# A change to a kernel

A Trainium2 kernel in Tile for eight cores. Each change is traced through the code before it is run; then its result is given, and at the end why.

## The inputs

From the reference program:

~~~python
D_MODEL = 1024
BATCH = 1
SEQ = 512
DEPTH = 2
GRID_W = 64
CTX_LEN = 256
EPS = 1e-6
D_BRANCH = D_MODEL // 2
N_BRANCH = 3
HEAD_DIM = 64
ATT_HEADS = D_BRANCH // HEAD_DIM
ATT_KV_HEADS = ATT_HEADS // 4
WINDOW = 128
ATT_BLOCK = 128
ROPE_BASE = 10000.0
HG_DK = 128
HG_HEADS = D_BRANCH // HG_DK
HG_DV = D_BRANCH // HG_HEADS
HG_CHUNK = 64
MLP_CHUNK = 128
MLP_GROUP_DIM = 128
MLP_GROUPS = D_BRANCH // MLP_GROUP_DIM
D_FF = -(-8 * D_MODEL // (3 * 256)) * 256
IN_SPLITS = (ATT_HEADS * HEAD_DIM, ATT_KV_HEADS * HEAD_DIM, ATT_KV_HEADS * HEAD_DIM,
             D_BRANCH, D_BRANCH, D_BRANCH, D_BRANCH, D_BRANCH,
             D_BRANCH, D_BRANCH, N_BRANCH * D_MODEL)
D_IN = sum(IN_SPLITS)
kernel_name = "hybrid_gated_parallel_dit_block"
_drawn_inputs = setup_float32
def setup_float32(seed: int = 0) -> dict:
    key = jax.random.key(0)
    ks = jax.random.split(key, 24)
    nrm = lambda k, shape, s: jax.random.normal(k, shape, jnp.float32) * s
    D = D_MODEL
    return {
        'x': nrm(ks[0], (BATCH, SEQ, D), 1.0),
        'c': nrm(ks[1], (BATCH, D), 1.0),
        'ctx': nrm(ks[2], (BATCH, CTX_LEN, D), 1.0),
        'c_ctx': nrm(ks[3], (D,), 1.0),
        'w_ada': nrm(ks[4], (DEPTH, D, 6 * D), 0.5 * D ** -0.5),
        'b_ada': nrm(ks[5], (DEPTH, 6 * D), 0.02),
        'norm1_g': 1.0 + nrm(ks[6], (DEPTH, D), 0.02),
        'norm2_g': 1.0 + nrm(ks[7], (DEPTH, D), 0.02),
        'w_in': nrm(ks[8], (DEPTH, D, D_IN), D ** -0.5),
        'attn_sink': nrm(ks[9], (DEPTH, ATT_HEADS), 1.0),
        'hg_lb_logits': nrm(ks[10], (DEPTH, 2, D_BRANCH), 1.0),
        'hg_norm_g': 1.0 + nrm(ks[11], (DEPTH, D_BRANCH), 0.02),
        'mlp_v_norm_g': 1.0 + nrm(ks[12], (DEPTH, D_BRANCH), 0.02),
        'mlp_v_norm_b': nrm(ks[13], (DEPTH, D_BRANCH), 0.02),
        'mlp_ws': nrm(ks[14], (DEPTH, MLP_GROUPS, MLP_CHUNK, MLP_CHUNK), MLP_CHUNK ** -0.5),
        'mlp_bs': 1.0 + nrm(ks[15], (DEPTH, MLP_GROUPS, MLP_CHUNK), 0.02),
        'w_branch': nrm(ks[16], (DEPTH, N_BRANCH, D_BRANCH, D), D_BRANCH ** -0.5),
        'w_out': nrm(ks[17], (DEPTH, D, D), D ** -0.5),
        'w_ffn_gate': nrm(ks[18], (DEPTH, D, D_FF), D ** -0.5),
        'w_ffn_up': nrm(ks[19], (DEPTH, D, D_FF), D ** -0.5),
        'w_ffn_down': nrm(ks[20], (DEPTH, D_FF, D), D_FF ** -0.5),
        'final_norm_g': 1.0 + nrm(ks[21], (D,), 0.02),
    }
def setup_float32(seed=0):
    import zlib
    import numpy as np
    out = dict(_drawn_inputs(seed))
    spreads = {}
    factors = {'ctx': 3.551,
     'norm1_g': 5.764,
     'norm2_g': 6.793,
     'attn_sink': 8.0,
     'hg_lb_logits': 8.0,
     'hg_norm_g': 8.0,
     'mlp_v_norm_g': 8.0,
     'mlp_v_norm_b': 8.0,
     'mlp_bs': 8.0,
     'final_norm_g': 2.743}
    for name, (base, spread) in spreads.items():
        noise = np.random.default_rng([zlib.crc32(name.encode()), seed]).standard_normal(out[name].shape)
        drawn = base * np.exp(spread * noise) if base else spread * noise
        out[name] = __import__('jax').numpy.asarray(drawn.astype(out[name].dtype))
    for name, factor in factors.items():
        out[name] = (out[name] * factor).astype(out[name].dtype)
    return out
def setup_inputs():
    return {k: jnp.asarray(v).astype(jnp.bfloat16) for k, v in setup_float32(0).items()}
~~~

## The kernel

This version passes the check below. Parts that the changes do not touch are left out, as marked.

~~~python
import numpy as np
import ml_dtypes
import concourse.bass as bass
from concourse import mybir
BF = mybir.dt.bfloat16
F32 = mybir.dt.float32
ALU = mybir.AluOpType
ACT = mybir.ActivationFunctionType
AX = mybir.AxisListType
G8 = [list(range(8))]
ALL = ("core_a", "core_b", "hbm")
EPS = 1e-6
# ... lines 13 to 26 left out
def _consts():
# ... lines 28 to 49 left out
        lev.append(np.concatenate(blocks, axis=1))
        msk.append(np.concatenate(masks, axis=1))
# ... lines 52 to 66 left out
    ident = np.eye(128, dtype=np.float32)
# ... lines 68 to 70 left out
    misc = np.concatenate([sel, ident, mleft, mright], axis=1).astype(ml_dtypes.bfloat16)
# ... lines 72 to 83 left out
def kernel(tc, ins, outs):
# ... lines 85 to 97 left out
    with st:
        P1 = st.enter_context(tc.sbuf_pool(name="p1", bufs=1))
# ... lines 100 to 102 left out
        def bank(name, tag, dt=F32):
            return PS.tile([128, 512 if dt == F32 else 1024], dt, name=name, tag=tag, bufs=2)
        def bank2(name):
            return PS.tile([128, 2, 512], F32, name=name, tag="sp", bufs=1)
        def t1(shape, dt, name, **kw):
            return P1.tile(shape, dt, name=name, tag=name, **kw)
        def bc(ap, axis, shape):
            return ap.unsqueeze(axis).to_broadcast(shape)
# ... lines 111 to 114 left out
        mm = nc.tensor.matmul
        V = nc.vector
        A_ = nc.scalar
        def set_ln():
            A_.preload_act_table_set("natural_log_exp_and_others")
        def set_et():
            A_.preload_act_table_set("exp_and_others")
# ... lines 122 to 127 left out
        misc = t1([128, 640], BF, "misc")
        A_.dma_start(out=misc[:, 256:640], in_=misc_d[:, 256:640])
        A_.dma_start(out=vrow[0:8, :], in_=ins["c"][0].rearrange("(k p) -> k p", p=128))
        A_.dma_start(out=vrow[8:16, :], in_=ins["c_ctx"][:].rearrange("(k p) -> k p", p=128))
        A_.dma_start(out=vrow[16:18, :], in_=ins["b_ada"][0, bass.ds(pid * 256, 256)].rearrange("(k p) -> k p", p=128))
        A_.dma_start(out=vrow[18:34, :], in_=ins["norm1_g"][:].rearrange("l (k p) -> (l k) p", p=128))
        ident = misc[:, 256:384]
        mleft = misc[:, 384:512]
        mright = misc[:, 512:640]
        ADA = {"a": (0, 0, 2, "wbc", 16), "b": (0, 2048, 4, "SC", 66), "c": (1, 0, 6, "SA", 70)}
        wada = {}
        def load_ada(key, on=None):
            l, c0, nb, tg, _ = ADA[key]
# ... lines 141 to 145 left out
        brow = P1.tile([1, 772], BF, name="brow", tag="vn")
        wR = [None, None]
        wA = [None, None]
        wG = [None, None]
# ... lines 150 to 183 left out
        for (key, n) in (("mlp_bs", 128), ("mlp_v_norm_g", 64), ("mlp_v_norm_b", 64), ("hg_lb_logits", 128), ("attn_sink", 1)):
# ... lines 185 to 188 left out
        wsr = t1([128, 2, 128], BF, "wsr")
# ... lines 190 to 225 left out
        ones1 = t1([1, 128], BF, "ones1")
# ... lines 227 to 234 left out
        SEG = [(0, 64, 0), (64, 96, 1)]
        xT = t1([128, 8, 96], F32, "xT")
        for h in range(2):
            pt = bank(f"xt{h}", "b1", BF)
# ... lines 239 to 242 left out
        def collect(groups, stream):
            sync = []
            for sends, acq in groups:
                sync += acq
            with tc.collective(replica_groups=G8, shared_outs=sync, sems=len(groups), stream=stream) as cc:
                tots = []
                for (sends, acq), rv in zip(groups, cc.sems):
                    tot = 0
                    for (o, i, mode) in sends:
                        if mode == "agk":
                            tot += cc.remote_dma_broadcast_einops(o, i, remote_sem=rv, repeat="R p k n -> S p k R n")
                        elif mode == "ag":
                            tot += cc.remote_dma_broadcast_einops(o, i, remote_sem=rv, repeat="R p f -> S p R f")
                        else:
                            tot += cc.remote_dma_broadcast_einops(o, i, remote_sem=rv, rearrange="R p S f -> S p R f")
                    tots.append(tot)
                for (sends, acq), rv, tot in zip(groups, cc.sems, tots):
                    cc.wait_inc(rv, tot, acquire=acq)
        adaS = [{}, {}]
        adav = {}
        def ada(key):
            l, c0, nb, _, bo_ = ADA[key]
            ps = bank(f"ada{key}", "pt")
            for i in range(nb):
                for k in range(8):
                    mm(ps[:, 2 * i:2 * i + 2], wada[key][:, k, i * 128:(i + 1) * 128], scT[:, k, :], start=(k == 0), stop=(k == 7))
            mine = P1.tile([128, 2 * nb], F32, name=f"adam{key}", tag=f"adam{key}")
            V.tensor_tensor(mine[:].rearrange("p (i w) -> p i w", w=2), ps[:, 0:2 * nb].rearrange("p (i w) -> p i w", w=2),
                            bc(vv(bo_, nb), 2, [128, nb, 2]), ALU.add)
            allv = P1.tile([128, 8, 2 * nb], F32, name=f"adaa{key}", tag=f"adaa{key}")
            collect([([(allv[:], mine[:], "ag")], [allv[:]])], "ada")
            adav[key] = allv[:].rearrange("p r (i w) -> p (r i) w", w=2).rearrange("p (v j) w -> p v j w", j=8)
        def ada_1(key):
            l = ADA[key][0]
            v = adav[key]
            A1 = P1.tile([128, 8, 2], F32, name=f"A1_{l}", tag=f"A1_{l}")
            V.scalar_tensor_tensor(A1[:], v[:, 1], 1.0, bc(n1g[l], 2, [128, 8, 2]), ALU.add, ALU.mult)
            adaS[l].update(A1=A1, B1=v[:, 0])
        def ada_2(key):
            l = ADA[key][0]
            v = adav[key]
            o = 0 if key == "b" else 2
            A2 = P1.tile([128, 8, 2], F32, name=f"A2_{l}", tag=f"A2_{l}")
            V.scalar_tensor_tensor(A2[:], v[:, o + 2], 1.0, bc(n2g[l], 2, [128, 8, 2]), ALU.add, ALU.mult)
            gg = P1.tile([128, 2, 8, 2], F32, name=f"gg_{l}", tag=f"gg_{l}")
            V.tensor_scalar(gg[:, 0], v[:, o], 0.5, None, ALU.mult)
            V.tensor_scalar(gg[:, 1], v[:, o + 3], 0.5, None, ALU.mult)
            adaS[l].update(A2=A2, B2=v[:, o + 1], g1=gg[:, 0], g2=gg[:, 1])
        def warm(n):
# ... lines 292 to 297 stand in the diff
            sq = P1.tile([128, 8, hi - lo], BF, name=f"sq{w}", tag=f"sq{w}")
            for h in range(2):
                A_.activation(sq[:, 4 * h:4 * h + 4], xT[:, 4 * h:4 * h + 4, lo:hi], ACT.Square)
            sqt[w] = sq
        def norm_rs(w):
            lo, hi, _ = SEG[w]
            n = hi - lo
            ps = bank("nps", "b1")
            for k in range(8):
                mm(ps[:, 0:n], onesD[:], sqt[w][:, k, :], start=(k == 0), stop=(k == 7))
            rs = P1.tile([128, n], F32, name=f"rs{w}", tag=f"rs{w}")
            rsqrt(rs[:], ps[:, 0:n])
            rst[w] = rs
        def norm_xa(w, A):
            lo, hi, _ = SEG[w]
            n = hi - lo
            xa = P1.tile([128, 8, n], F32, name=f"xa{w}", tag=f"xa{w}")
            V.tensor_tensor(xa[:], xT[:, :, lo:hi], bc(A[:, :, w], 2, [128, 8, n]), ALU.mult)
# ... lines 316 to 333 left out
        for w in range(2):
            lo, hi, _ = SEG[w]
# ... lines 336 to 338 left out
            V.tensor_tensor(hs[:], xT[:, :, lo:hi], bc(rst[w][:], 1, [128, 8, n]), ALU.mult)
            hraw.append(hs)
        vT = t1([128, 76], F32, "vT")
        pv = bank("pv", "pt", BF)
        nc.tensor.transpose(pv[:, 0:34], vrow[:], ident[0:34, 0:34])
# ... lines 344 to 349 left out
        cth = t1([128, 16], F32, "cth")
        A_.activation(cth[:], vv(0, 16), ACT.Exp, scale=-1.0)
        V.tensor_scalar(cth[:], cth[:], UMAX, 1.0, ALU.min, ALU.add)
        V.reciprocal(cth[:], cth[:])
# ... lines 354 to 360 stand in the diff
        hgh = t1([128, 2, 4], F32, "hgh")
        def late_vectors():
            pv = bank("pv", "pt", BF)
            nc.tensor.transpose(pv[:, 0:42], wrow[:], ident[0:42, 0:42])
            V.tensor_copy(vT[:, 34:76], pv[:, 0:42])
            V.tensor_scalar(hgh[:].rearrange("p l h -> p (l h)"), vv(50, 8), 0.5, None, ALU.mult)
        hT = [hx0, hc0]
        first = None
        def modulate(w, k, eng):
            h_ = hT[w]
            a_, b_ = adaS[0]["A1"][:, k, w:w + 1], adaS[0]["B1"][:, k, w:w + 1]
            if eng == "v":
                return V.tensor_scalar(h_[:, k, :], h_[:, k, :], a_, b_, ALU.mult, ALU.add)
            return A_.activation(h_[:, k, :], h_[:, k, :], ACT.Identity, scale=a_, bias=b_)
        for k in (0, 1, 2, 3, 4):
            first = modulate(0, k, "v")
        for k in (5, 6, 7):
            modulate(0, k, "a")
# ... lines 379 to 385 stand in the diff
                V.tensor_copy(bcs[:, o:o + n], pb[:, 0:n])
        bsb = [bcs[:, 0:128], bcs[:, 128:256]]
        vgb = [bcs[:, 256:320], bcs[:, 320:384]]
# ... lines 389 to 395 left out
        hold(nc.sync.dma_start(out=misc[:, 0:256], in_=misc_d[:, 0:256]), first)
# ... lines 397 to 412 left out
        def layer(l, hx, hc):
            need = l == 0
            S = adaS[l]
            W = 96 if need else 64
            LO = 0 if need else 2
            wr, wa = wR[l], wA[l]
            segs = SEG if need else SEG[:1]
            rv = P1.tile([128, 6, 256], BF, name="rv", tag="rv")
# ... lines 421 to 426 left out
            def lhs(tt, k):
                return hc[:, k, 128 * tt:128 * tt + 128] if tt < 2 else hx[:, k, 128 * (tt - 2):128 * (tt - 1)]
            def rowp(tt, tag):
                ps = bank("rowp", tag)
                for t in (tt, tt + 1):
                    o = (t - tt) * 256
                    for k in range(8):
                        i_ = mm(ps[:, o:o + 256], lhs(t, k), wr[:, k, 128:384], start=(k == 0), stop=(k == 7))
                        mark.setdefault("first", i_)
                        if tt < 2:
                            mark.setdefault("ctx", i_)
                pv_ = ps[:].rearrange("p (t n) -> p t n", t=2)
                A_.activation(u[:, tt:tt + 2, :], pv_[:, :, 128:256], ACT.Exp, scale=-1.0)
                V.tensor_copy(rv[:, tt:tt + 2, 128:256], pv_[:, :, 0:128])
            def rowv(a, b, tag):
                ps = bank("rowv", tag)
                for t in range(a, b):
# ... lines 444 to 451 stand in the diff
                if l == 1:
                    lu = P1.tile([128, 4, 128], F32, name="lu", tag="scr3", bufs=2)
# ... lines 454 to 471 stand in the diff
            rowp(2, "pa")
            if need:
                for k in (0, 1, 2, 3, 4):
                    modulate(1, k, "v")
                for k in (5, 6, 7):
                    modulate(1, k, "a")
# ... lines 478 to 498 stand in the diff
                load_br(1, mark["ctx"])
                load_wo(1, mark["ctx"])
                load_winG(1, mark["ctx"])
                load_brc(1, mark["ctx"])
            px = projx(wa, 0, "pa")
            xc = P1.tile([128, 512], BF, name="xc", tag="xc")
# ... lines 505 to 510 stand in the diff
                for tt in range(a, b):
                    nc.tensor.transpose(pk[:, (tt - a) * 128:(tt - a + 1) * 128], kr[:, tt, :], ident)
                A_.copy(kT[:, a * 128:b * 128], pk[:, 0:(b - a) * 128])
# ... lines 514 to 523 stand in the diff
            for tt in range(6):
                mm(pe_[:, 1, 256 + tt:257 + tt], nhi[:, tt, :], lev[:, 1152:1153], start=True, stop=True)
            ke = P1.tile([128, 6, 128], BF, name="ke", tag="ke")
            A_.activation(ke[:, 2:6, :], pe_[:, 0, :].rearrange("p (t n) -> p t n", t=4), ACT.Exp, scale=-1.0)
            A_.activation(ke[:, 0:2, :], pe_[:, 1, 0:256].rearrange("p (t n) -> p t n", t=2), ACT.Exp, scale=-1.0)
# ... lines 529 to 543 stand in the diff
            for dst, o, tg in ((aq, 0, "b1"), (ak, 128, "pa")):
                pr = bank("pr", tg)
                mm(pr[0:64, :], misc[:, o:o + 64], xc[:], start=True, stop=False)
                mm(pr[0:64, :], misc[:, o + 64:o + 128], xs[:], start=False, stop=True)
                A_.copy(dst[:], pr[0:64, :])
            pr = bank("pr", "pt")
            mm(pr[0:64, 0:256], misc[:, 128:192], qkc[:], start=True, stop=True)
            A_.copy(akc[:], pr[0:64, 0:256])
            ag_src = P1.tile([64, 8, 2, W], BF, name=f"ag_src{W}", tag="ag_src")
            c_src = P1.tile([128, 8, W], BF, name=f"c_src{W}", tag="c_src")
            o_src = P1.tile([128, 8, W], BF, name=f"o_src{W}", tag="o_src")
            g_src = P1.tile([128, 8, 3, W], BF, name=f"g_src{W}", tag="g_src")
            g_d = P1.tile([128, 8, 3, W], BF, name=f"g_d{W}", tag="g_d")
# ... lines 557 to 559 left out
            cuT = P1.tile([128, 768], BF, name="cuT", tag="cuT")
            tb = P1.tile([64, 768], F32, name="tb", tag="scr3", bufs=2)
            kvs = P1.tile([128, 6, 128], F32, name="kvs", tag="scr3", bufs=2)
            Sst = P1.tile([128, 6, 128], F32, name="Sst", tag="e1")
            Sin = P1.tile([128, 6, 128], BF, name="Sin", tag="Sin")
            GP = nc.gpsimd
            def states():
                for (a, b) in ((2, 6), (0, 2)):
# ... lines 568 to 574 stand in the diff
                    if i == 0:
                        V.memset(Sst[:, 0, :], 0.0)
                    if need or i >= 2:
                        GP.tensor_copy(Sin[:, bass.ds(ci, 1), :].rearrange("p a n -> p (a n)"), Sst[:, i, :])
                    if i < 5:
                        V.scalar_tensor_tensor(Sst[:, i + 1, :], Sst[:, i, :], Dt[:, bass.ds(ci, 1)],
                                               kvs[:, bass.ds(ci, 1), :].rearrange("p a n -> p (a n)"), ALU.mult, ALU.add)
            def f_bgcu(c):
                ps = projc(wa, 2, "b1") if c else projx(wa, 2, "b1")
# ... lines 584 to 591 stand in the diff
                A_.activation(g_src[:, :, b, lo:hi], ps[:, 0:n].rearrange("p (s w) -> p s w", s=8), ACT.Tanh, scale=0.5)
            def mlp_norm():
                sm = P1.tile([128, 6, 2], F32, name="sm", tag="sm")
                V.tensor_reduce(sm[:].rearrange("p t w -> p (t w)"), sta[:].rearrange("p r f -> p f r"), AX.X, ALU.add)
# ... lines 596 to 599 left out
                V.tensor_scalar(var[:], var[:], 0.0, EPS, ALU.max, ALU.add)
                nc.gpsimd.tensor_tensor(var[:], var[:], nhalf[:].to_broadcast([128, 6]), ALU.pow)
                mark["sm"], mark["var"] = sm, var
            def mlp_norm2():
                sm, var = mark["sm"], mark["var"]
                vn = P1.tile([128, 6, 64], F32, name="vn", tag="vn")
                V.tensor_tensor(vn[:], cvv, bc(sm[:, :, 0], 2, [128, 6, 64]), ALU.subtract)
                vb = P1.tile([128, 6, 64], BF, name="vb", tag="vb")
                V.tensor_tensor(vb[:], vn[:], bc(var[:], 2, [128, 6, 64]), ALU.mult)
                mark["vn"] = vb
            def mlp_norm3():
                vn = mark["vn"]
                V.tensor_tensor(vn[:], vn[:], bc(vgb[l], 1, [128, 6, 64]), ALU.mult)
                vnb = P1.tile([128, 6, 64], BF, name="vnb", tag="vnb")
                V.tensor_tensor(vnb[:], vn[:], bc(vbb[l], 1, [128, 6, 64]), ALU.add)
                mark["vnb"] = vnb
            def mlp_out():
                vnb = mark["vnb"]
                for (a, b, lo, hi) in ((2, 6, 0, 64), (0, 2, 64, 96)) if need else ((2, 6, 0, 64),):
# ... lines 619 to 635 stand in the diff
                qc = qT[:, tt * 128:(tt + 1) * 128]
                kc = kT[:, tt * 128:(tt + 1) * 128]
                for h in range(2):
                    pa = bank("parg", "pa")
                    mark["args"] = mm(pa[:], nhi[:, tt, :], lev[:, 512 * h:512 * h + 512], start=True, stop=True)
# ... lines 641 to 647 stand in the diff
                qc = qT[:, tt * 128:(tt + 1) * 128]
                kc = kT[:, tt * 128:(tt + 1) * 128]
                att = P2.tile([128, 8, 128], BF, name="att", tag="att")
                for h in range(2):
                    pt = bank("patt", "pt")
                    for a in range(4 * h, 4 * h + 4):
                        mm(pt[:, (a % 4) * 128:(a % 4 + 1) * 128], EK[:, a, :] if a < 7 else kc, EQ[:, a, :] if a < 7 else qc,
# ... lines 655 to 663 stand in the diff
                if tt < 2:
                    A_.activation(o_src[:, 4 * tt:4 * tt + 4, 64:96], po[:, 0:128].rearrange("p (s w) -> p s w", s=4), ACT.Copy, scale=QS)
                else:
                    A_.activation(o_src[:, 2 * (tt - 2):2 * (tt - 2) + 2, 0:64], po[:, 0:128].rearrange("p (s w) -> p s w", s=2), ACT.Copy, scale=QS)
            Pms, PTs = {}, {}
            def locs_of(qi):
                j = qi - 2
                return [t for t in (j - 1, j, j + 1) if 0 <= t < 4] if qi >= 2 else []
            def at_score(qi):
                j = qi - 2
                locs = locs_of(qi)
                qa = aq[:, j * 128:(j + 1) * 128] if qi >= 2 else qkc[0:64, qi * 128:(qi + 1) * 128]
                nk = len(locs) + 2
                sp = bank2("sp")
                sf = sp[:].rearrange("p a n -> p (a n)")
                if locs:
# ... lines 680 to 682 left out
                    mm(sf[:, 0:nl_], qa, ak[:, locs[0] * 128:locs[0] * 128 + nl_], start=True, stop=not (ml or mr), skip_group_check=True)
                    if ml:
                        mm(sf[:, 0:128], ident, mleft, start=False, stop=not mr, skip_group_check=True)
# ... lines 686 to 688 left out
                for u_ in range(2):
                    mm(sf[:, c0 + 128 * u_:c0 + 128 * u_ + 128], qa, akc[:, 128 * u_:128 * u_ + 128], start=True, stop=True)
                nkk = nk * 128
                mm(sf[:, nkk:nkk + 1], ones1[:], sink8[:, l:l + 1], start=True, stop=True)
                mx = P2.tile([128, 1], F32, name="mx", tag="mx")
                V.tensor_reduce(mx[:], sf[:, 0:nkk + 1], AX.X, ALU.max)
# ... lines 695 to 698 left out
                A_.activation(Pm[:, 0:nkk + 1], sf[:, 0:nkk + 1], ACT.Exp, bias=nb[:], scale=0.125, accum_out=den[:])
                Pms[qi] = (Pm, den, nkk)
            def at_norm(qi):
                Pm, den, nkk = Pms[qi]
                V.reciprocal(den[:], den[:])
                V.tensor_scalar(Pm[:, 0:nkk], Pm[:, 0:nkk], den[:], None, ALU.mult)
                Pms[qi] = Pm
            def at_tr(qi):
                nk = len(locs_of(qi)) + 2
                pp = bank("pp", "b1", BF)
                for a in range(nk):
                    nc.tensor.transpose(pp[:, a * 128:(a + 1) * 128], Pms[qi][:, a * 128:(a + 1) * 128], ident)
# ... lines 711 to 798 stand in the diff
            orr = P1.tile([128, 4, W], F32, name=f"orr{W}", tag="kT")
            bT = P1.tile([128, 4, W], BF, name=f"bT{W}", tag="xs")
            mT = P1.tile([128, 8, W], BF, name=f"mT{W}", tag="qT")
            odv = o_d[:].rearrange("p (h e) w -> p h e w", e=2)
            gdv = g_d[:].rearrange("p r b w -> p (r b) w").rearrange("p (b j) w -> p b j w", b=3)
            bgh = P1.tile([128, 4, W], F32, name=f"bgh{W}", tag="scr3", bufs=2)
            def ro_pre(w):
                lo, hi, _ = SEG[w]
                n = hi - lo
                V.tensor_tensor(bgh[:, :, lo:hi], ag_d[:].rearrange("p r b w -> p r b w")[:, 1:9:2, 1, lo:hi],
                                bc(hgh[:, l, :], 2, [128, 4, n]), ALU.mult)
            def ro_sum(w):
                lo, hi, _ = SEG[w]
                V.tensor_tensor(os_[:, :, lo:hi], odv[:, :, 0, lo:hi], odv[:, :, 1, lo:hi], ALU.add)
                V.tensor_tensor(osq[:, :, lo:hi], os_[:, :, lo:hi], os_[:, :, lo:hi], ALU.mult)
                V.tensor_tensor(os_[:, :, lo:hi], os_[:, :, lo:hi], bgh[:, :, lo:hi], ALU.mult)
            def ro_rs(w):
                lo, hi, _ = SEG[w]
                n = hi - lo
                ph = bank("ph", "b1")
                phv = ph[:, 0:4 * n].rearrange("p (h w) -> p h w", h=4)
                for h in range(4):
                    mm(phv[:, h], onesH[:], osq[:, h, lo:hi], start=True, stop=True)
                A_.activation(orr[:, :, lo:hi], phv, ACT.Ln, bias=epsT[:])
                A_.activation(orr[:, :, lo:hi], orr[:, :, lo:hi], ACT.Exp, scale=-0.5)
            def ro_b(w):
                lo, hi, _ = SEG[w]
                V.tensor_tensor(bT[:, :, lo:hi], os_[:, :, lo:hi], orr[:, :, lo:hi], ALU.mult)
            gms = {}
            def mg_ac(w, j0, jn, tag):
                lo, hi, _ = SEG[w]
# ... lines 830 to 840 left out
                def evac():
                    V.scalar_tensor_tensor(gm[:, 0, j0:j0 + jn], gdv[:, 0, j0:j0 + jn, lo:hi], 1.0, pyv[:, 0], ALU.add, ALU.mult)
                    V.scalar_tensor_tensor(gm[:, 1, j0:j0 + jn], gdv[:, 2, j0:j0 + jn, lo:hi], 1.0, pyv[:, 1], ALU.add, ALU.mult)
                    V.tensor_tensor(gm[:, 0, j0:j0 + jn], gm[:, 0, j0:j0 + jn], gm[:, 1, j0:j0 + jn], ALU.add)
                return evac
            def mg_b(w, tags):
                lo, hi, _ = SEG[w]
# ... lines 848 to 859 left out
            def resid(w, views, g):
                lo, hi, _ = SEG[w]
                n = hi - lo
                for (j0, jn, pv_) in views:
                    tmp = P1.tile([128, 8, n], F32, name=f"rt{w}", tag="scr3", bufs=2)
                    V.tensor_tensor(tmp[:, j0:j0 + jn], pv_, bc(g[:, j0:j0 + jn, w], 2, [128, jn, n]), ALU.mult)
                    V.tensor_tensor(xT[:, j0:j0 + jn, lo:hi], xT[:, j0:j0 + jn, lo:hi], tmp[:, j0:j0 + jn], ALU.add)
            def outp(w, nk, pick, g, tags, mid=None):
                lo, hi, _ = SEG[w]
                n = hi - lo
                jn = 8 // len(tags)
                for t_, tg in enumerate(tags):
                    p1_ = bank("pwo", tg)
                    v_ = p1_[:, 0:jn * n].rearrange("p (j w) -> p j w", j=jn)
                    for j in range(t_ * jn, t_ * jn + jn):
# ... lines 875 to 877 left out
                        if mid is not None and j == 1:
                            mid()
                    resid(w, [(t_ * jn, jn, v_)], g)
            def outp_parts(w, parts, pick, g, tags):
                n = SEG[w][1] - SEG[w][0]
                jn = 8 // len(tags)
                vs = [bank("pwo", tg)[:, 0:jn * n].rearrange("p (j w) -> p j w", j=jn) for tg in tags]
                for pi, (a, b) in enumerate(parts):
                    for t_ in range(len(tags)):
                        for j in range(t_ * jn, t_ * jn + jn):
                            for k in range(a, b):
                                lw, rh = pick(j, k)
                                mm(vs[t_][:, j - t_ * jn], lw, rh, start=(pi == 0 and j == t_ * jn and k == a),
# ... lines 891 to 893 left out
            def wout(w):
                lo, hi, _ = SEG[w]
                outp(w, 8, lambda j, k: (wo[l][:, k, j * 128:(j + 1) * 128], mT[:, k, lo:hi]), S["g1"], (("pt", "pt"), ("b1",))[w])
            ev0 = mg_ac(0, 0, 4, "pt")
            for w in range(len(segs)):
                ro_pre(w)
# ... lines 900 to 916 stand in the diff
            if need:
                mg_b(1, ("b1",))
            xa = norm_xa(0, S["A2"])
# ... lines 920 to 922 left out
            if need:
                wout(1)
                norm_sq(1)
# ... lines 926 to 932 stand in the diff
            for (lo, hi, w) in segs:
                n = hi - lo
                N = 8 * n
# ... lines 936 to 939 left out
                for i in range(3):
                    M = 128 if i < 2 else 96
                    pg = bank("pg", "pa")
                    pu = bank("pu", "pt")
                    for (pp_, gu) in ((pg, 0), (pu, 1)):
                        for k in range(8):
                            i_ = mm(pp_[0:M, 0:N], wg[l][:, k, gu, i * 128:i * 128 + M], hsrc[:, k, :], start=(k == 0), stop=(k == 7))
                            if ffirst is None and (gu == 1 or not need):
# ... lines 948 to 950 left out
                    th = P2.tile([128, 512], F32, name="th", tag="E")
                    A_.activation(th[0:M, 0:N], pg[0:M, 0:N], ACT.Tanh, scale=0.5)
                    V.scalar_tensor_tensor(th[0:M, 0:N], th[0:M, 0:N], 1.0, pg[0:M, 0:N], ALU.add, ALU.mult)
# ... lines 954 to 966 left out
            set_ln()
            def down(w, mid=None):
# ... lines 969 to 972 left out
                outp(w, 24, pick, S["g2"], (("b1", "b1"), ("pa", "pt"))[w], mid) if need else outp_parts(w, ((0, 16), (16, 24)), pick, S["g2"], ("b1", "b1"))
            down(0)
            if not need:
# ... lines 976 to 980 left out
            def mid():
                norm_rs(0)
                res.append(norm_send(0, xa, S1["B1"]))
            down(1, mid)
            hx = res[0]
            norm_sq(1)
# ... lines 987 to 992 stand in the diff
        norm_sq(0)
        xa = P1.tile([128, 8, 64], F32, name="xa0", tag="xa0")
        V.tensor_tensor(xa[:], xT[:, :, 0:64], bc(fng, 2, [128, 8, 64]), ALU.mult)
# ... lines 996 to 998 left out
        for h in range(2):
            V.tensor_tensor(fo[:, 4 * h:4 * h + 4], xa[:, 4 * h:4 * h + 4], bc(rst[0][:], 1, [128, 4, 64]), ALU.mult)
            pf = bank("pf", "b1", BF)
            for k in range(4):
                nc.tensor.transpose(pf[0:64, k * 128:(k + 1) * 128], fo[:, 4 * h + k, :], ident)
            fr = P1.tile([64, 512], BF, name=f"fr{h}", tag=("xc", "xs")[h])
            if h == 0:
                A_.copy(fr[:], pf[0:64, 0:512])
# ... lines 1007 to 1009 left out
            groups.append(([(fa[:], fr[:], "ag")], [fa[:]], fa))
        collect([g_[0:2] for g_ in groups], "main")
        for h in range(2):
            (nc.sync, nc.scalar)[h].dma_start(out=outs[0][0].rearrange("(r p) n -> p r n", r=8)[:, :, 512 * h:512 * h + 512], in_=groups[h][2][:])
~~~

## The check

Each version is built for the chip and then run in the instruction-level simulator with its race detector on. The run must end, and the outputs must be finite and agree with the reference within bounds. A version can fail by a data race, a semaphore race, a deadlock, NaN or inf, wrong values, a read of memory that it has not written, or a refusal by the build. The simulator fills memory that was never written with NaN and refuses most reads of bytes that still belong to an earlier tile. Tile gives a tile its slot at its first write; tiles of one tag take their slots in the order in which the code first writes them, while other ready work may be reordered; a deadlock over slots is found when the kernel is built.

## Change 1, to the kernel above

~~~diff
--- before.py
+++ after.py
@@ -292,6 +292,10 @@
             pz = bank("pz", "b1")
             for _ in range(n):
                 mm(pz[:], ident, lev[:, 0:512], start=True, stop=True)
+        def warm0(n):
+            pz = bank("pz", "b1")
+            for _ in range(n):
+                mm(pz[:, 0:384], ident, misc[:, 256:640], start=True, stop=True)
         sqt, rst = {}, {}
         def norm_sq(w):
             lo, hi, _ = SEG[w]
@@ -354,7 +358,9 @@
         scT = t1([128, 8, 2], BF, "scT")
         V.tensor_tensor(scT[:].rearrange("p k w -> p w k"), cth[:].rearrange("p (w k) -> p w k", w=2),
                         vv(0, 16).rearrange("p (w k) -> p w k", w=2), ALU.mult)
+        warm0(8)
         ada("a")
+        warm0(13)
         hx0 = gather(0, hraw[0])
         hc0 = gather(1, hraw[1])
         ada_1("a")
@@ -379,7 +385,6 @@
         bcs = t1([128, 768], BF, "bcs")
         sink8 = t1([1, 2], BF, "sink8")
         def row_consts():
-            V.tensor_scalar(sink8[:], brow[0:1, 768:770], 8.0, None, ALU.mult)
             for (o, n) in ((0, 512), (512, 256)):
                 pb = bank("pbc", "b1")
                 mm(pb[:, 0:n], ones1[:], brow[0:1, o:o + n], start=True, stop=True)
@@ -444,8 +449,8 @@
                     o = (t - a) * 128
                     for k in range(8):
                         mm(ps[:, o:o + 128], lhs(t, k), wr[:, k, 0:128], start=(k == 0), stop=(k == 7))
-                V.tensor_copy(rv[:, a:b, 0:128], ps[:, 0:(b - a) * 128].rearrange("p (t n) -> p t n", n=128))
-            def fgate(a, b):
+                return lambda: V.tensor_copy(rv[:, a:b, 0:128], ps[:, 0:(b - a) * 128].rearrange("p (t n) -> p t n", n=128))
+            def fgate(a, b, hook=None):
                 n = b - a
                 V.tensor_scalar(u[:, a:b], u[:, a:b], UMAX, None, ALU.min)
                 A_.activation(nl[:, a:b], u[:, a:b], ACT.Ln, bias=1.0)
@@ -454,18 +459,22 @@
                     V.tensor_tensor(lu[:, 0:n], u[:, a:b], bc(lbv[:], 1, [128, n, 128]), ALU.mult)
                 A_.activation(e1[:, a:b], nl[:, a:b], ACT.Exp, scale=-1.0)
                 if l == 1:
+                    if hook is not None:
+                        hook()
                     A_.activation(lu[:, 0:n], lu[:, 0:n], ACT.Ln, bias=1.0)
                     V.tensor_tensor(nl[:, a:b], nl[:, a:b], lu[:, 0:n], ALU.subtract)
                     V.tensor_tensor(e1[:, a:b], e1[:, a:b], bc(olb[:], 1, [128, n, 128]), ALU.mult)
                 V.tensor_copy(nhi[:, a:b], nl[:, a:b])
+                if hook is not None and l == 0:
+                    hook()
                 V.tensor_tensor(kr[:, a:b], u[:, a:b], e1[:, a:b], ALU.mult)
             def projx(w_, ct, tag):
-                px = bank("px", tag)
+                px = bank("px", tag) if isinstance(tag, str) else tag
                 for k in range(8):
                     mm(px[:], w_[:, k, ct * 128:(ct + 1) * 128], hx[:, k, :], start=(k == 0), stop=(k == 7))
                 return px
             def projc(w_, ct, tag):
-                pc = bank("pc", tag)
+                pc = bank("pc", tag) if isinstance(tag, str) else tag
                 for k in range(8):
                     mm(pc[:, 0:256], w_[:, k, ct * 128:(ct + 1) * 128], hc[:, k, :], start=(k == 0), stop=(k == 7))
                 return pc
@@ -478,21 +487,26 @@
             rowp(4, "pt")
             fgate(2, 6)
             rowp(0, "pa")
-            fgate(0, 2)
-            set_et()
             qT = P1.tile([128, 768], BF, name="qT", tag="qT")
             tq = P1.tile([128, 768], F32, name="tq", tag="scr3", bufs=2)
-            def qsilu(ps, a, b):
-                A_.activation(tq[:, a:b], ps[:, 0:b - a], ACT.Tanh, scale=0.5)
-                V.scalar_tensor_tensor(qT[:, a:b], tq[:, a:b], 1.0, ps[:, 0:b - a], ALU.add, ALU.mult)
-            qsilu(projx(wa, 1, "b1"), 256, 768)
-            rowv(2, 6, "pt")
-            if need:
-                qsilu(projc(wa, 1, "b1"), 0, 256)
-            rowv(0, 2, "pt")
-            if need:
-                row_consts()
-                late_vectors()
+            qp = bank2("qp")
+            projx(wa, 1, qp[:, 0, :])
+            ev_va = rowv(2, 6, "pt")
+            if need:
+                projc(wa, 1, qp[:, 1, :])
+            ev_vb = rowv(0, 2, "pt")
+            if need:
+                V.tensor_scalar(sink8[:], brow[0:1, 768:770], 8.0, None, ALU.mult)
+            fgate(0, 2, ev_va)
+            ev_vb()
+            set_et()
+            def qtanh(a, b, h):
+                A_.activation(tq[:, a:b], qp[:, h, 0:b - a], ACT.Tanh, scale=0.5)
+            def qmul(a, b, h):
+                V.scalar_tensor_tensor(qT[:, a:b], tq[:, a:b], 1.0, qp[:, h, 0:b - a], ALU.add, ALU.mult)
+            qtanh(256, 768, 0)
+            if need:
+                qtanh(0, 256, 1)
             if need:
                 load_winR(1, None)
             else:
@@ -505,6 +519,9 @@
             xs = P1.tile([128, 512], BF, name="xs", tag="xs")
             V.tensor_tensor(xc[:], px[:], cs[:, 0:512], ALU.mult)
             V.tensor_tensor(xs[:], px[:], cs[:, 512:1024], ALU.mult)
+            qmul(256, 768, 0)
+            if need:
+                qmul(0, 256, 1)
             kT = P1.tile([128, 768], BF, name="kT", tag="kT")
             for (a, b) in ((2, 6), (0, 2)) if need else ((2, 6),):
                 pk = bank("pk", "b1", BF)
@@ -514,10 +531,6 @@
             pc = projc(wa, 0, "pt")
             qkc = P1.tile([128, 256], BF, name="qkc", tag="qkc")
             A_.copy(qkc[:], pc[:, 0:256])
-            pw = bank("pw", "b1", BF)
-            nc.tensor.transpose(pw[:, 0:128], wsr[:, l, :], ident)
-            wsT = P1.tile([128, 128], BF, name="wsT", tag="wsT")
-            V.tensor_copy(wsT[:], pw[:, 0:128])
             pe_ = bank2("pend")
             mm(pe_[:, 0, :], lev[:, 1024:1152], nhi[:, 2:6, :], start=True, stop=True)
             mm(pe_[:, 1, 0:256], lev[:, 1024:1152], nhi[:, 0:2, :], start=True, stop=True)
@@ -529,15 +542,6 @@
             Dt = P1.tile([128, 6], F32, name="Dt", tag="Dt")
             A_.activation(Dt[:], pe_[:, 1, 256:262], ACT.Exp, scale=-1.0)
             V.tensor_tensor(ke[:], ke[:], kr[:], ALU.mult)
-            stt = P1.tile([128, 12], F32, name="stt", tag="stt")
-            sv = stt[:].rearrange("p (t w) -> p t w", w=2)
-            cvv = rv[:, :, 64:128]
-            V.tensor_reduce(sv[:, :, 0], cvv, AX.X, ALU.add)
-            sta = P1.tile([128, 8, 12], F32, name="sta", tag="sta")
-            sqf = P1.tile([128, 6, 64], F32, name="sqf", tag="scr3", bufs=2)
-            V.tensor_tensor(sqf[:], cvv, cvv, ALU.mult)
-            V.tensor_reduce(sv[:, :, 1], sqf[:], AX.X, ALU.add)
-            collect([([(sta[:], stt[:], "ag")], [sta[:]])], "stat")
             aq = P1.tile([64, 512], BF, name="aq", tag="aq")
             ak = P1.tile([64, 512], BF, name="ak", tag="ak")
             akc = P1.tile([64, 256], BF, name="akc", tag="akc")
@@ -568,7 +572,7 @@
                     kvp = bank("kvp", "pt")
                     for tt in range(a, b):
                         mm(kvp[:, (tt - a) * 128:(tt - a + 1) * 128], ke[:, tt, :], rv[:, tt, 128:256], start=True, stop=True)
-                    V.tensor_copy(kvs[:, a:b, :], kvp[:, 0:(b - a) * 128].rearrange("p (t n) -> p t n", n=128))
+                    A_.copy(kvs[:, a:b, :], kvp[:, 0:(b - a) * 128].rearrange("p (t n) -> p t n", n=128))
             def states_rec():
                 for i in range(6):
                     ci = vslot[i]
@@ -584,8 +588,8 @@
                 n, t0, lo, hi = (256, 0, 64, 96) if c else (512, 256, 0, 64)
                 A_.copy(cuT[64:128, t0:t0 + n], ps[64:128, 0:n])
                 A_.activation(tb[:, t0:t0 + n], ps[0:64, 0:n], ACT.Tanh, scale=0.5)
-                V.scalar_tensor_tensor(ag_src[:, :, 1, lo:hi], tb[:, t0:t0 + n].rearrange("p (s w) -> p s w", s=8), 1.0,
-                                       ps[0:64, 0:n].rearrange("p (s w) -> p s w", s=8), ALU.add, ALU.mult)
+                post.append(lambda: V.scalar_tensor_tensor(ag_src[:, :, 1, lo:hi], tb[:, t0:t0 + n].rearrange("p (s w) -> p s w", s=8), 1.0,
+                                                           ps[0:64, 0:n].rearrange("p (s w) -> p s w", s=8), ALU.add, ALU.mult))
             def f_gate(b, c):
                 ps = projc(wG[l], b, "b1") if c else projx(wG[l], b, "b1")
                 n, lo, hi = (256, 64, 96) if c else (512, 0, 64)
@@ -619,17 +623,14 @@
                     n = b - a
                     pm = bank("pm", "pt")
                     for tt in range(a, b):
-                        mm(pm[64:128, (tt - a) * 128:(tt - a + 1) * 128], vnb[:, tt, :], wsT[:], start=True, stop=True)
-                    def evac(a=a, b=b, lo=lo, hi=hi, n=n, pm=pm):
-                        mt = P1.tile([128, 4, 128], BF, name="mt", tag="mt")
-                        V.tensor_tensor(mt[64:128, 0:n, :], pm[64:128, 0:n * 128].rearrange("p (t n) -> p t n", n=128),
-                                        bc(bsb[l][64:128], 1, [64, n, 128]), ALU.add)
-                        V.tensor_tensor(c_src[64:128, :, lo:hi], mt[64:128, 0:n, :].rearrange("p t (s w) -> p (t s) w", w=hi - lo),
-                                        cuT[64:128, a * 128:b * 128].rearrange("p (s w) -> p s w", s=8), ALU.mult)
-                    post.append(evac)
+                        mm(pm[64:128, (tt - a) * 128:(tt - a + 1) * 128], vnb[:, tt, :], wsT[:], start=True, stop=False)
+                        mm(pm[64:128, (tt - a) * 128:(tt - a + 1) * 128], ones1[:, 0:64], bsb[l][0:1], start=False, stop=True)
+                    post.append(lambda a=a, b=b, lo=lo, hi=hi, n=n, pm=pm: V.tensor_tensor(
+                        c_src[64:128, :, lo:hi], pm[64:128, 0:n * 128].rearrange("p (s w) -> p s w", s=8),
+                        cuT[64:128, a * 128:b * 128].rearrange("p (s w) -> p s w", s=8), ALU.mult))
             post = []
             Es, EQs, EKs, atts = {}, {}, {}, {}
-            def hg_args(tt, kv_eng):
+            def hg_args(tt):
                 E = P2.tile([128, 8, 128], BF, name="E", tag="E")
                 EQ = P2.tile([128, 8, 128], BF, name="EQ", tag="EQ")
                 EK = P2.tile([128, 7, 128], BF, name="EK", tag="EK")
@@ -641,7 +642,7 @@
                     A_.activation(E[:, 4 * h:4 * h + 4].rearrange("p a n -> p (a n)"), pa[:], ACT.Exp, scale=-1.0)
                     V.tensor_tensor(EQ[:, 4 * h:4 * h + 4], E[:, 4 * h:4 * h + 4], bc(qc, 1, [128, 4, 128]), ALU.mult)
                     m = 4 - h
-                    kv_eng.tensor_tensor(EK[:, 4 * h:4 * h + m], E[:, 4 * h:4 * h + m], bc(kc, 1, [128, m, 128]), ALU.mult)
+                    V.tensor_tensor(EK[:, 4 * h:4 * h + m], E[:, 4 * h:4 * h + m], bc(kc, 1, [128, m, 128]), ALU.mult)
                 EQs[tt], EKs[tt] = EQ, EK
             def hg_att(tt):
                 EQ, EK = EQs[tt], EKs[tt]
@@ -655,9 +656,14 @@
                            start=True, stop=True)
                     V.tensor_tensor(att[:, 4 * h:4 * h + 4].rearrange("p a n -> p (a n)"), pt[:], msk[:, 512 * h:512 * h + 512], ALU.mult)
                 atts[tt] = att
-            def hg_out(tt):
+            obk = {}
+            def obank(key):
+                if key not in obk:
+                    obk[key] = bank("po", "b1")
+                return obk[key]
+            def hg_out(tt, key):
                 att, EQ = atts[tt], EQs[tt]
-                po = bank("po", "b1")
+                po = obank(key)
                 for a in range(8):
                     mm(po[:, 0:128], rv[:, tt, 128:256], att[:, a, :], start=(a == 0), stop=False)
                 mm(po[:, 0:128], Sin[:, tt, :], EQ[:, 7, :], start=False, stop=True)
@@ -711,88 +717,101 @@
                 PT = P2.tile([128, 640], BF, name="PT", tag="PT")
                 A_.copy(PT[:, 0:nk * 128], pp[:, 0:nk * 128])
                 PTs[qi] = PT
-            def at_out(qi):
+            def at_out(qi, key):
                 j = qi - 2
                 tiles = [t + 2 for t in locs_of(qi)] + [0, 1]
                 nk = len(tiles)
-                po = bank("pao", "b1")
+                po = obank(key)
                 for a, t in enumerate(tiles):
-                    mm(po[0:64, 0:128], rv[:, t, 0:64], PTs[qi][:, a * 128:(a + 1) * 128], start=(a == 0), stop=(a == nk - 1))
+                    mm(po[0:64, 128:256], rv[:, t, 0:64], PTs[qi][:, a * 128:(a + 1) * 128], start=(a == 0), stop=(a == nk - 1))
                 if qi < 2:
-                    A_.copy(ag_src[:, 4 * qi:4 * qi + 4, 0, 64:96], po[0:64, 0:128].rearrange("p (s w) -> p s w", s=4))
+                    A_.copy(ag_src[:, 4 * qi:4 * qi + 4, 0, 64:96], po[0:64, 128:256].rearrange("p (s w) -> p s w", s=4))
                 else:
-                    A_.copy(ag_src[:, 2 * j:2 * j + 2, 0, 0:64], po[0:64, 0:128].rearrange("p (s w) -> p s w", s=2))
-            if need:
-                F1 = {0: lambda: f_bgcu(0), 1: lambda: f_gate(0, 0), 2: lambda: f_gate(1, 0), 3: lambda: f_gate(2, 0), 4: lambda: f_gate(0, 1)}
-                F2 = {0: lambda: f_bgcu(1), 1: lambda: (ada("b"), ada("c")), 3: mlp_out, 4: lambda: f_gate(1, 1)}
+                    A_.copy(ag_src[:, 2 * j:2 * j + 2, 0, 0:64], po[0:64, 128:256].rearrange("p (s w) -> p s w", s=2))
+            if need:
+                F1 = {0: lambda: f_bgcu(0), 1: lambda: f_gate(0, 0), 2: lambda: f_gate(1, 0), 3: lambda: f_gate(2, 0), 4: lambda: f_gate(0, 1),
+                      5: lambda: (f_gate(1, 1), f_gate(2, 1))}
+                F2 = {0: lambda: f_bgcu(1), 1: lambda: (ada("b"), ada("c"), row_consts(), late_vectors())}
                 order = (2, 3, 4, 5, 0, 1)
-                nrm = 0
             else:
-                F1 = {0: lambda: f_bgcu(0), 1: lambda: f_gate(0, 0), 2: lambda: f_gate(1, 0)}
-                F2 = {2: mlp_out}
+                F1 = {0: lambda: f_bgcu(0), 1: lambda: f_gate(0, 0), 2: lambda: f_gate(1, 0), 3: lambda: f_gate(2, 0)}
+                F2 = {}
                 order = (2, 3, 4, 5)
-                nrm = 0
             at_score(order[0])
-            hg_args(order[0], V)
+            at_norm(order[0])
+            hg_args(order[0])
             states()
-            at_norm(order[0])
-            states_rec()
+            pw = bank("pw", "b1", BF)
+            nc.tensor.transpose(pw[:, 0:128], wsr[:, l, :], ident)
+            wsT = P1.tile([128, 128], BF, name="wsT", tag="wsT")
+            V.tensor_copy(wsT[:], pw[:, 0:128])
+            stt = P1.tile([128, 12], F32, name="stt", tag="stt")
+            sv = stt[:].rearrange("p (t w) -> p t w", w=2)
+            cvv = rv[:, :, 64:128]
+            V.tensor_reduce(sv[:, :, 0], cvv, AX.X, ALU.add)
+            sta = P1.tile([128, 8, 12], F32, name="sta", tag="sta")
+            sqf = P1.tile([128, 6, 64], F32, name="sqf", tag="scr3", bufs=2)
+            V.tensor_tensor(sqf[:], cvv, cvv, ALU.mult)
+            V.tensor_reduce(sv[:, :, 1], sqf[:], AX.X, ALU.add)
+            collect([([(sta[:], stt[:], "ag")], [sta[:]])], "stat")
             if need:
                 load_wg(0, mark["args"])
                 load_br(0, mark["args"])
                 load_brc(0, mark["args"])
             for i, tt in enumerate(order):
                 last = i == len(order) - 1
-                for p_ in post:
-                    p_()
-                post.clear()
                 if i == 1 and not need:
                     load_wg(1, mark["args"])
                 if i == 2:
                     load_wd(l, 0, mark["args"])
-                if i in F1:
-                    F1[i]()
+                F1[i]()
+                hg_att(tt)
                 at_tr(tt)
-                if not last:
+                if last:
+                    set_ln()
+                else:
                     at_score(order[i + 1])
-                if i > 0:
-                    hg_out(order[i - 1])
-                hg_att(tt)
-                if not last:
+                if i == 3:
+                    mlp_out()
+                for p_ in post:
+                    p_()
+                post.clear()
+                if i == 1:
+                    hg_out(order[0], "h0")
+                if last:
+                    at_out(tt, i)
+                    hg_out(tt, i)
+                else:
+                    if i > 0:
+                        hg_out(tt, i)
                     at_norm(order[i + 1])
-                    hg_args(order[i + 1], GP)
-                at_out(tt)
-                if i == nrm:
+                    hg_args(order[i + 1])
+                    at_out(tt, i)
+                if i == 0:
+                    states_rec()
+                if i == 1:
                     mlp_norm()
-                if i == nrm + 1:
+                if i == 2:
                     mlp_norm2()
-                if i == nrm + (2 if need else 1):
                     mlp_norm3()
                 if i in F2:
                     F2[i]()
+                for p_ in post:
+                    p_()
+                post.clear()
                 if need and i == 4:
                     ada_2("b")
-            if need:
-                f_gate(2, 1)
-                hg_out(order[-1])
-            else:
-                px = bank("px", "b1")
-                for k in range(8):
-                    mm(px[:], wG[l][:, k, 256:384], hx[:, k, :], start=(k == 0), stop=(k == 7))
-                    if k == 4:
-                        hg_out(order[-1])
-                A_.activation(g_src[:, :, 2, 0:64], px[:].rearrange("p (s w) -> p s w", s=8), ACT.Tanh, scale=0.5)
-            set_ln()
+            warm(4)
             if need:
                 load_wo(0, mark["first"])
                 load_winA(1, None)
             collect([
+                ([(g_d[:].rearrange("p r b w -> p r (b w)"), g_src[:].rearrange("p r b w -> p r (b w)"), "a2a")], [g_d[:]]),
                 ([(ag_d[0:64, 1:9].rearrange("p r b w -> p r (b w)"), ag_src[:].rearrange("p r b w -> p r (b w)"), "a2a"),
                   (ag_d[64:128, 0:8].rearrange("p r b w -> p r (b w)"), ag_src[:].rearrange("p r b w -> p r (b w)"), "a2a"),
                   (c_d[0:64, 1:9], c_src[64:128], "a2a"),
                   (c_d[64:128, 0:8], c_src[64:128], "a2a")], [ag_d[:], c_d[:]]),
                 ([(o_d[:], o_src[:], "a2a")], [o_d[:]]),
-                ([(g_d[:].rearrange("p r b w -> p r (b w)"), g_src[:].rearrange("p r b w -> p r (b w)"), "a2a")], [g_d[:]]),
             ], "main")
             os_ = P1.tile([128, 4, W], F32, name=f"os{W}", tag="kr")
             osq = P1.tile([128, 4, W], BF, name=f"osq{W}", tag="xc")
@@ -900,17 +919,16 @@
             ro_sum(0)
             ro_rs(0)
             ev1 = mg_ac(0, 4, 4, "pt")
-            if need:
-                ro_sum(1)
-                ro_rs(1)
+            ev0()
             ro_b(0)
             ev2 = mg_ac(1, 0, 8, "pa") if need else None
-            ev0()
             ev1()
+            if need:
+                ro_sum(1)
             mg_b(0, ("pa", "b1"))
             if need:
+                ro_rs(1)
                 ro_b(1)
-            if need:
                 ev2()
             wout(0)
             norm_sq(0)
@@ -926,7 +944,7 @@
                 xa = norm_xa(1, S["A2"])
                 norm_rs(1)
                 hc2 = norm_send(1, xa, S["B2"])
-            warm(4 if need else 11)
+            warm(4 if need else 22)
             set_et()
             fds = []
             ffirst = None
@@ -987,6 +1005,7 @@
             xa = norm_xa(1, S1["A1"])
             norm_rs(1)
             hc = norm_send(1, xa, S1["B1"])
+            warm(3)
             return hx, hc
         hx, hc = layer(0, *hT)
         layer(1, hx, hc)
~~~

### Trace

1. The diff, in order.
 - `warm0`: new warm-up matmuls into a "b1" bank, called with 8 and 13 around `ada("a")`.
 - `row_consts` loses the `sink8` line, which reappears inside `layer`.
 - `rowv` returns its evacuation as a lambda; `fgate` takes a `hook`.
 - `projx`/`projc` accept a view in place of a tag. q goes into `bank2("qp")`, tag "sp"; `qsilu` splits into `qtanh` and `qmul`.
 - `row_consts()` and `late_vectors()` leave the start of the layer.
 - `pw`/`wsT` and the `stt`/`sta` block with its "stat" collective move after `states()`.
 - `kvs` is evacuated by ScalarE. `f_bgcu` defers its VectorE product to `post`.
 - `mlp_out` adds the bias by matmul and drops `mt`. `hg_args` uses VectorE throughout.
 - `obank` shares one "b1" bank between `hg_out` (columns 0:128) and `at_out` (128:256).
 - The trip loop, F1, F2 and the collective's groups are reordered; `evac` calls and warm counts change.

2. `warm0`: `mm(pz[:, 0:384], ident, misc[:, 256:640], ...)`. Columns 256 to 639 are 384 wide and come from `A_.dma_start(out=misc[:, 256:640], ...)`. Columns 0:256 load later and are not read. The output is 384 fp32 = 1536 bytes, inside a 2 KiB bank. This closes.

3. q in `qp`. `projx(wa, 1, qp[:, 0, :])` writes 512 fp32, one bank; `projc(..., qp[:, 1, :])` writes 256 columns of the next bank. Does `pend`, the same tag with one slot, overtake the last read? Both `qmul` calls are written before `pe_ = bank2("pend")` and its first matmul, and their inputs `tq` and `qp` do not depend on `pend`. In layer 1 half 1 of `qp` is neither written nor read, since all the calls that touch it are under `need`. This closes.

4. `rowv` and the hook. `ev_va` and `ev_vb` hold two "pt" banks. Between their matmuls and evacuations no other "pt" tile is first written: `fgate(0, 2, ev_va)` uses `u`, `nl`, `e1` and, in layer 1, `lu`. For l=0 the hook runs once after `nhi`; for l=1 once before the second Ln. Each path evacuates tiles 2..5 exactly once. The next "pt" bank, from `projc(wa, 0, "pt")`, comes later. This closes.

5. "scr3", two slots. First writes in layer 0 up to trip 0: `tq`, `kvs`, `sqf`, `tb`. `sqf` can follow `tq` because `qmul` has read it. `tb` comes at F1[0] while `kvs` lives until `states_rec` at the end of trip 0. Is a slot free? `sqf` is finished after `V.tensor_reduce(sv[:, :, 1], sqf[:], ...)`, which needs only `rv`. Slots come from a free pool, so `tb` can take that one. Its size is 768×4 = 3072 bytes, as for `kvs`. In layer 1 two `lu` tiles precede and are consumed inside their own `fgate`. This closes.

6. `obank`, "b1". Trip 0 uses key 0 for `at_out` only. Trip 1 fills "h0" for tile `order[0]`, drains it, then opens key 1: `hg_out` accumulates in 0:128 and stops, and then `at_out` starts in 128:256. Can the second start destroy the first result? The Trainium skill's PSUM page says that `first_mm` clears the bits over the bank but not the data, and the first group has ended, so its values remain. The last trip does the two in the other order, again one after the other. Accesses from two engines to one bank are serialized by the tracker. This closes. Trip 1 also keeps `att` for two tiles at once before `hg_out(order[0], "h0")`; P2's depth is in a line left out.

7. The bias in `mlp_out`: `ones1[:, 0:64]` is [1, 64] and `bsb[l][0:1]` is [1, 128], both BF, so the output is [64, 128] on partitions 64:128, matching `pm[64:128, ...]`. `bsb` is part of `bcs`, written by `row_consts`, now in trip 1; `mlp_out` runs in trip 3 and `mlp_norm3` in trip 2. `brow` has tag "vn", and the `vn` tile is first written in trip 2, after `row_consts` has read `brow`. This closes.

8. `sink8`: `V.tensor_scalar(sink8[:], brow[0:1, 768:770], ...)` precedes the first `at_score`, which reads `sink8[:, l:l + 1]`. This closes.

9. `late_vectors`: which columns does it write, and who reads them? It does `V.tensor_copy(vT[:, 34:76], pv[:, 0:42])`. The early transpose `pv[:, 0:34]` supplies only the 34 rows of `vrow`. So columns 34 to 75 have one printed writer.
 The readers: `ADA` gives "b" the offset 66 with nb = 4 and "c" the offset 70 with nb = 6. `ada` executes `bc(vv(bo_, nb), 2, [128, nb, 2])`, that is `vv(66, 4)` and `vv(70, 6)`. Together they cover 66..75, exactly the tail of the 76 columns. `vv`'s definition is left out, but `vv(0, 16)` for the two c vectors and `vv(50, 8)` inside `late_vectors` fit a column window of `vT`.
 The new call is `1: lambda: (ada("b"), ada("c"), row_consts(), late_vectors())`. A Python tuple is evaluated left to right, so both `ada` calls are recorded before `late_vectors`. Formerly `late_vectors()` stood at the start of layer 0, before the loop.

10. Does anything rescue that order? Tile takes dependencies from program order: the `vT[:, 34:76]` write recorded after `ada`'s read becomes a write-after-read, so it must follow the read. Could the scheduler swap them? That dependency forbids it. Does another call to `late_vectors` come first? The diff removes the only earlier one, and trip 0 has only `0: lambda: f_bgcu(1)`. `vT` has its own tag and one `t1` allocation, so the bytes do not belong to an earlier tile of that tag. The slot exists, as columns 0:34 were written long before. So the VectorE add that makes `mine` for "b" reads columns 66..69 that nothing has written, on every schedule and every core. The simulator holds NaN there.

11. Consequence: `mine` becomes NaN, is gathered into `allv`, and `ada_2("b")` at trip 4 would carry it to `A2` and `gg`. `ada_2` itself reads n2g after `late_vectors`, so it has no ordering fault of its own. `hgh` is read by `ro_pre` after the loop, which is also late enough.

12. The rest. The groups now send `g_d` first, with all sources written before. In `ro_*`, `ev0` and `ev1` run after their `mg_ac`, `ro_b(1)` after `ro_rs(1)`, and `ev2` after `mg_ac(1, ...)`. `mlp_norm` at trip 1 follows the "stat" collective. `states_rec` at the end of trip 0 precedes the first `hg_out` in trip 1. `kvs` copied by ScalarE reads PSUM and writes SBUF, which is legal.

13. Weighing: no build refusal or cycle appears in the printed lines. The one certain fault is step 9, the read of `vT` columns 66..75 before `late_vectors` writes them. It is met in layer 0, trip 1. NaN is its next visible effect, but the primary fault is a read of never-written memory. The forecast is a failure by that read, with NaN as the nearest alternative label.

Verdict before the run: it reads memory that it has not written, or goes out of bounds (chance of passing: 4 in 100).

### Result

The version read memory that it had not written, or went out of bounds.

~~~text
concourse.bass_interp.WorkerFailure: Worker process crashed during simulation: 4 (exit code 1)
Worker 4 raised RuntimeError: Attempt to read data for sbuf tensor vT_205 (id: 26) accessed memory that's uninitialized
~~~

## Trying a fix

Step 9 found it, and step 10 showed nothing rescues it. Worker 4's `vT_205` (id 26) is the `vT` tile; `ada("b")` reads its columns 66 to 69, and `ada("c")` 70 to 75, before `late_vectors()` fills 34 to 75. The repair must put that write before both.

~~~diff
--- before.py
+++ after.py
@@ -732,5 +732,5 @@
                 F1 = {0: lambda: f_bgcu(0), 1: lambda: f_gate(0, 0), 2: lambda: f_gate(1, 0), 3: lambda: f_gate(2, 0), 4: lambda: f_gate(0, 1),
                       5: lambda: (f_gate(1, 1), f_gate(2, 1))}
-                F2 = {0: lambda: f_bgcu(1), 1: lambda: (ada("b"), ada("c"), row_consts(), late_vectors())}
+                F2 = {0: lambda: f_bgcu(1), 1: lambda: (late_vectors(), ada("b"), ada("c"), row_consts())}
                 order = (2, 3, 4, 5, 0, 1)
             else:
~~~

The tuple now records the copy into `vT[:, 34:76]` before both `ada` calls, so their adds wait for it. `row_consts` still precedes `vn` in trip 2 and `mlp_norm3`, and the calls keep their banks: each "pt" and "b1" tile is drained inside its own call. The remaining risk is a fault elsewhere in this large change that the early crash hid, such as a left-out reader of `vT`. Chance of passing: 84 in 100.

The patched version passed the check.

The pass confirms that recording the write of the tail of `vT` first cures the refused read; the patched version was not run on a chip. Nothing of the change is given up: `late_vectors` stays deferred to trip 1, and the data dependence that the patch adds is the true one, of the two `ada` adds on the copy into `vT`. The columns tied to `ada` rest on the left-out `vv`. No other printed place needs the same mend.

## Why change 1 failed

The rule is that Tile takes dependencies from recorded order, so a read recorded ahead of the only write gets no wait for it. The simulator's refusal of unwritten SBUF exposes this. Before the change, `late_vectors()` stood ahead of the trip loop, and that protected both `ada` calls.

A chip would be harmed as well (not run): the add would take leftover SBUF bytes as `b_ada`, and the gathered modulation would be wrong.

The trace in hindsight. Steps 9 and 10 decided it, and they hold. The spread of NaN in step 11 was not reached, because the simulator refused the read itself. Step 9 inferred `vv` as a column window, a left-out line that the named tensor and the pass now support. Step 11's remark that `ada_2` reads n2g after `late_vectors` rests on a left-out definition, and step 6 left P2's depth open. The patched version keeps the rest of the change, so its pass settles, within the check, the doubts about "scr3", the shared "b1" bank, the bias matmul and `att`. Step 13 put the read of unwritten memory ahead of NaN as the label, and the result agreed.

To carry over. When the only writer of some columns of a tile is moved later, by whatever means, match its written columns to each reader's offset and width, and confirm that the write is recorded before the first read of them. In a tuple or list of calls, that order is the order of evaluation.
